# A change to a kernel

A Trainium2 kernel in raw Bass. Each change is traced through the code before it is run; then its result is given, and at the end why.

## The inputs

From the reference program:

~~~python
D_MODEL = 1024
BATCH = 1
SEQ = 512
DEPTH = 2
GRID_W = 64
CTX_LEN = 256
HEAD_DIM = 64
N_GROUPS = 4
GROUP_WIDTH = D_MODEL // N_GROUPS
MIX_WIDTH = N_GROUPS * GROUP_WIDTH
N_HEADS = GROUP_WIDTH // HEAD_DIM
N_KV_HEADS = N_HEADS // 2
KV_WIDTH = N_KV_HEADS * HEAD_DIM
WIN = 128
BLOCK = 128
NA_ROWS = 8
NA_COLS = 16
HGRN_CHUNK = 64
D_FF = 256 * ((8 * D_MODEL // 3 + 255) // 256)
CONV_W = 3
ROPE_BASE = 10000.0
ALPHA = (2 * DEPTH) ** 0.25
BETA = (8 * DEPTH) ** -0.25
EPS = 1e-6
IN_SPLIT = (GROUP_WIDTH, KV_WIDTH, KV_WIDTH,
            GROUP_WIDTH, KV_WIDTH, KV_WIDTH,
            GROUP_WIDTH, GROUP_WIDTH, GROUP_WIDTH, GROUP_WIDTH, GROUP_WIDTH,
            GROUP_WIDTH, GROUP_WIDTH, GROUP_WIDTH)
IN_WIDTH = sum(IN_SPLIT)
kernel_name = 'hybrid_parallel_groups_dit_block'
_drawn_inputs = setup_inputs
def setup_inputs(seed: int = 0) -> dict:
    key = jax.random.key(seed)
    ks = jax.random.split(key, 19)
    f32 = jnp.float32
    nrm = lambda k, shape, s: jax.random.normal(k, shape, f32) * s
    return {
        'x': nrm(ks[0], (BATCH, SEQ, D_MODEL), 1.0),
        'c': nrm(ks[1], (BATCH, D_MODEL), 1.0),
        'ctx': nrm(ks[2], (BATCH, CTX_LEN, D_MODEL), 1.0),
        'c_ctx': nrm(ks[3], (D_MODEL,), 1.0),
        'w_mod': nrm(ks[4], (DEPTH, D_MODEL, 6 * D_MODEL), 0.5 * D_MODEL ** -0.5),
        'b_mod': nrm(ks[5], (DEPTH, 6 * D_MODEL), 0.02),
        'w_in': nrm(ks[6], (DEPTH, D_MODEL, IN_WIDTH), D_MODEL ** -0.5),
        'w_out': nrm(ks[7], (DEPTH, MIX_WIDTH, D_MODEL), BETA * MIX_WIDTH ** -0.5),
        'ln_g': 1.0 + nrm(ks[8], (DEPTH, 2, D_MODEL), 0.02),
        'ln_b': nrm(ks[9], (DEPTH, 2, D_MODEL), 0.02),
        'attn_sink': nrm(ks[10], (DEPTH, N_HEADS), 1.0),
        'qk_norm': 1.0 + nrm(ks[11], (DEPTH, 2, HEAD_DIM), 0.02),
        'hgrn_lb_logits': nrm(ks[12], (2, DEPTH, GROUP_WIDTH), 1.0),
        'hgrn_onorm': 1.0 + nrm(ks[13], (DEPTH, GROUP_WIDTH), 0.02),
        'na_rpb': nrm(ks[14], (DEPTH, N_HEADS, 2 * NA_ROWS - 1, 2 * NA_COLS - 1), 0.1),
        'ffn_w_up': nrm(ks[15], (DEPTH, D_MODEL, 2 * D_FF), D_MODEL ** -0.5),
        'ffn_conv_w': nrm(ks[16], (DEPTH, CONV_W, 2 * D_FF), CONV_W ** -0.5),
        'ffn_conv_b': nrm(ks[17], (DEPTH, 2 * D_FF), 0.02),
        'ffn_w_down': nrm(ks[18], (DEPTH, D_FF, D_MODEL), BETA * D_FF ** -0.5),
    }
def setup_inputs(seed=0):
    import zlib
    import numpy as np
    out = dict(_drawn_inputs(seed))
    spreads = {}
    factors = {'ctx': 6.257,
     'c_ctx': 2.754,
     'b_mod': 5.721,
     'attn_sink': 64.0,
     'qk_norm': 8.0,
     'hgrn_lb_logits': 8.0,
     'hgrn_onorm': 47.695,
     'na_rpb': 64.0,
     'ffn_conv_b': 8.0}
    for name, (base, spread) in spreads.items():
        noise = np.random.default_rng([zlib.crc32(name.encode()), seed]).standard_normal(out[name].shape)
        drawn = base * np.exp(spread * noise) if base else spread * noise
        out[name] = jnp.asarray(drawn.astype(out[name].dtype))
    for name, factor in factors.items():
        out[name] = (out[name] * factor).astype(out[name].dtype)
    return out
~~~

## The kernel

This version passes the check below. Parts that the changes do not touch are left out, as marked.

~~~python
import concourse.bass as bass
from concourse import mybir
from contextlib import ExitStack
import math
D_MODEL, SEQ, CTX, DEPTH = 1024, 512, 256, 2
P = 128
KT = D_MODEL // P
TOK = SEQ + CTX
NLT, NCT = SEQ // P, CTX // P
NT = NLT + NCT
HEADS, HD = 4, 64
D_FF = 256 * ((8 * D_MODEL // 3 + 255) // 256)
FT = D_FF // P
ALPHA = (2 * DEPTH) ** 0.25
EPS = 1e-6
SCALE = HD ** -0.5
NEG = -1e30
LEVELS = 7
GRID_W, NA_ROWS, NA_COLS = 64, 8, 16
# ... lines 20 to 25 stand in the diff
IN_ORDER = (QC, GC, IC, FCF, FCB, QA, KVA, QB, KVB, QD, KD, VD)
FEATURE = (QC, FCF, FCB, QD, KD)
LATENT_ONLY = (QA, QB, QC, GC, QD)
OWN_SLOTS = 9
MOD_FIRST = 8
def weight_stream():
    s = [("mod", 0, i, 0) for i in range(MOD_FIRST)]
    for l in range(DEPTH):
        extra = list(range(MOD_FIRST, 24)) if l == 0 else []
        for n, i in enumerate(IN_ORDER):
            s.append(("in", l, i, 0))
            for _ in range(2):
                if extra:
                    s.append(("mod", 0, extra.pop(0), 0))
        assert not extra
        s += [("out", l, n, g) for n in range(2) for g in range(KT // KDN)]
        nxt = list(range(24)) if l + 1 < DEPTH else []
        for j in range(FT):
            s.append(("up", l, j, 0))
            for _ in range(2 if j < 2 else 1):
                if nxt:
                    s.append(("mod", l + 1, nxt.pop(0), 0))
        assert not nxt
# ... lines 49 to 52 left out
def hybrid_backbone(nc, weights, x, ctx_in, consts, masks, params, bias_d, ln_rows, out):
# ... lines 54 to 56 left out
    def sb(name, cols, dt=f32):
        return stack.enter_context(nc.sbuf_tensor(name, [P, cols], dt))
    def sem(name):
        return stack.enter_context(nc.semaphore(name))
    with stack:
# ... lines 62 to 64 left out
        W = sb("W", 9984)
        WR = sb("WR", RING * SLOT)
        CN = sb("CN", 1024)
        MK = sb("MK", 2 * LEVELS * 64, u8)
# ... lines 69 to 71 left out
        ST = sb("ST", 4 * 32 + 64 + 64)
        PS = [stack.enter_context(nc.psum_tensor(f"PS{i}", [P, 1024], f32)) for i in range(4)]
        def bank(n, cols=512):
            return PS[n // 2][:, (n % 2) * 512:(n % 2) * 512 + cols]
# ... lines 76 to 79 left out
        cq, ci = uview(0, 2, TOK), uview(1536, NT, 256)
# ... lines 81 to 87 left out
        ident = CN[:, 0:128]
# ... lines 89 to 91 left out
        mk4 = MK[:, :].rearrange("p (d m t) -> p d m t", d=2, m=LEVELS)
# ... lines 93 to 115 left out
        EX = [W[:, i * 1152:(i + 1) * 1152].rearrange("p (e t) -> p e t", e=9) for i in range(2)]
        QE = [W[:, 2304 + i * 1024:2304 + (i + 1) * 1024] for i in range(2)]
        QL = [q[:, P:].rearrange("p (m h t) -> p m h t", m=LEVELS, h=2) for q in QE]
        KE = [W[:, 4352 + i * 1024:4352 + (i + 1) * 1024].rearrange("p (e t) -> p e t", e=8) for i in range(2)]
        YB = [W[:, 6400 + i * 256:6400 + (i + 1) * 256] for i in range(2)]
        QK = [W[:, 6912 + i * 128:6912 + (i + 1) * 128] for i in range(2)]
        KB = [W[:, 7424 + i * 128:7424 + (i + 1) * 128] for i in range(4)]
        CB = [W[:, 7936 + i * 128:7936 + (i + 1) * 128] for i in range(2)]
        AT = [[W[:, 8192 + (2 * d + i) * 256:8192 + (2 * d + i + 1) * 256].rearrange("p (h t) -> p h t", h=2)
               for i in range(2)] for d in range(2)]
        SS = W[:, 9216:9728].rearrange("p (d b v) -> p d b v", d=2, b=2)
        KDT = [W[:, 9728 + i * 128:9728 + (i + 1) * 128] for i in range(2)]
        osq = W[:, 0:1536]
        PB = [W[:, i * 768:(i + 1) * 768] for i in range(3)]
        PT = [W[:, 2304 + i * 768:2304 + (i + 1) * 768] for i in range(2)]
        OB = [W[:, 3840 + i * 256:3840 + (i + 1) * 256] for i in range(2)]
# ... lines 132 to 137 left out
        DEC = ST[:, 216:220]
# ... lines 139 to 151 left out
        dve_step = sem("dve_step")
# ... lines 153 to 170 left out
        subs = sem("subs")
        expd = sem("expd")
        qe = sem("qe")
        ke = sem("ke")
        maps = sem("maps")
        kdt = sem("kdt")
        kd_in = sem("kd_in")
        atd = sem("atd")
# ... lines 179 to 181 left out
        s_new = sem("s_new")
# ... lines 183 to 322 left out
        for l in range(DEPTH):
            au = atts_of[l]
            first_item = len(flat)
            for i in range(len(au) + LAG + 3):
# ... lines 327 to 336 left out
                for it in its:
                    o = Job()
                    o.kind, o.a, o.lo, o.hi, o.eng = it
                    if o.eng == "act":
# ... lines 341 to 358 left out
        for key in STREAM:
            if key[0] == "up":
                for half in range(2):
                    u = Job()
                    u.kind, u.l, u.j, u.half, u.key = "up", key[1], key[2], half, key
# ... lines 364 to 412 left out
                        n_read += 1
                        release["down" if i else "out", l, n, g] = (slot_read, n_read)
                    else:
                        release["down" if i else "out", l, n, g] = (
                            acc_sum, 2 * tiles_before[m] + (n + 1) * tiles(l))
        def wait_all(eng, *pairs):
            for s, v in pairs:
                if v > 0:
                    eng.wait_ge(s, v)
        def att_end(l):
            return len([a for a in atts if a.l <= l])
        def unit_end(l):
            us = [u for u in units if u.l <= l]
# ... lines 426 to 439 stand in the diff
            for dst, src in ((PR[:, 0:1248], params), (CN[:, :], consts), (W[:, 0:2 * LEVELS * 64], masks)):
                sp.dma_start(dst, src).then_inc(consts_in, 16)
            sp.dma_start(h3[:, 0:NLT, :], x.rearrange("(t p) d -> p t d", p=P)).then_inc(h_in, 16)
            sp.dma_start(h3[:, NLT:NT, :], ctx_in.rearrange("(t p) d -> p t d", p=P)).then_inc(h_in, 16)
            for n, key in enumerate(STREAM):
                if n >= RING:
                    sp.wait_ge(*release[STREAM[n - RING]])
                half = key[0] == "down" and key[3] == DN_GROUPS - 1 and FT % KDN
                cols = (FT % KDN) * 512 if half else SLOT
                sp.dma_start(ring[:, n % RING, 0:cols], weights[n, :, 0:cols]).then_inc(w_arrived[n % RING], 16)
        @block.tensor
        def _(pe):
            def slot(key):
# ... lines 453 to 455 left out
            def mod_products(wk, b):
                for jj in range(2):
                    for k in range(KT):
                        mm = pe.matmul(bank(b)[:, 2 * jj:2 * jj + 2], wk[:, k, jj * P:(jj + 1) * P], scv[:, k, :],
                                       start=(k == 0), stop=(k == KT - 1))
                mm.then_inc(mod_sum, 1)
            def mod_sums(mac, out4):
                pe.wait_ge(mac_done, mac)
                for jj in range(2):
                    for v in range(2):
                        mm = pe.matmul(out4[:, 2 * jj + v:2 * jj + v + 1], macc[:, mac % 2, v, jj * P:(jj + 1) * P], ones,
                                       start=True, stop=True)
                mm.then_inc(mod_sum, 1)
# ... lines 469 to 472 left out
            def transposes(m):
# ... lines 474 to 477 left out
                for k in range(KT):
# ... lines 479 to 481 left out
                    for t in range(NLT):
                        if m > 0 and k == 0:
                            pe.wait_ge(ln_done, tiles_before[m - 1] + t + 1)
                        mm = pe.transpose(bank(k % 2)[:, t * P:(t + 1) * P], h3[:, t, k * P:(k + 1) * P], ident)
                    mm.then_inc(tp_lat, 1)
                if with_ctx:
                    for k in range(KT):
# ... lines 489 to 493 left out
                        for t in range(NCT):
                            mm = pe.transpose(bank(2 + k % 2)[:, t * P:(t + 1) * P],
                                              h3[:, NLT + t, k * P:(k + 1) * P], ident)
                        mm.then_inc(tp_ctx, 1)
# ... lines 498 to 501 left out
            def projections(l, js):
                for j in js:
                    if j.kind == "mod":
                        pe.wait_ge(mod_done, MOD_FIRST + j.mac - 1)
                        mod_sums(j.mac, bank(5))
# ... lines 507 to 512 left out
                    if j.kind == "feat":
                        lo, hi = (0, SEQ) if j.b == 0 else (SEQ, TOK)
                        for k in range(KT):
                            mm = pe.matmul(bank(j.bank)[:, 0:hi - lo], wk[:, k, j.a * P:(j.a + 1) * P],
                                           x3[:, k, lo:hi], start=(k == 0), stop=(k == KT - 1))
                    else:
                        for i in range(2):
                            t = 2 * j.a + i
                            for k in range(KT):
                                mm = pe.matmul(bank(j.bank)[:, i * 256:(i + 1) * 256], x3[:, k, t * P:(t + 1) * P],
                                               wk[:, k, :], start=(k == 0), stop=(k == KT - 1))
                    mm.then_inc(job_sum, 1)
                    for q in j.turns:
# ... lines 526 to 528 left out
                        tb = bank(6 + q.r % 2)
                        r3 = rot[:, q.r % 3, :].rearrange("p (i c) -> p i c", i=2)
                        if q.slot in (QA, QB):
                            for g in range(2):
                                for i in range(2):
                                    mm = pe.transpose(tb[:, g * 256 + i * P:g * 256 + (i + 1) * P],
                                                      r3[:, i, g * P:(g + 1) * P], ident)
                        else:
                            for i in range(2):
                                mm = pe.transpose(tb[:, i * P:(i + 1) * P], r3[:, i, 0:P], ident)
                        mm.then_inc(rot_tp, 1)
            def hgrn(l):
                us = units_of[l]
                wait_all(pe, (mod_done, own_of[l][-1].after[1]), (qk_in, max(j.r for j in jobs_of[l] if j.rope) + 1))
# ... lines 543 to 561 stand in the diff
                        ob = bank(7)
                        pe.wait_ge(atd, u.no + 1)
                        if u.no >= 1:
                            pe.wait_ge(o_out, u.no)
                        if u.step >= 1:
                            prev = [w for w in us if w.d == u.d and w.b == u.b and w.step == u.step - 1][0]
                            pe.wait_ge(s_new, prev.ns + 1)
                        pe.matmul(ob[:, P:P + 2], QK[u.g % 2], sel, start=True, stop=True)
                        for hh in range(2):
                            oh = ob[:, hh * 64:(hh + 1) * 64]
                            pe.matmul(oh, QE[u.g % 2][:, 0:P], SS[:, u.d, u.b, hh * 64:(hh + 1) * 64],
                                      start=True, stop=False)
                            mm = pe.matmul(oh, AT[u.d][u.no % 2][:, hh, :], vslice[:, hh * 64:(hh + 1) * 64],
                                           start=False, stop=True)
# ... lines 576 to 589 stand in the diff
                n = 0
                for b in range(2):
                    for lo, hi in ((0, NLT), (NLT, tiles(l))):
                        if hi > lo:
                            for t in range(lo, hi):
                                mm = pe.transpose(bank(n)[:, (t - lo) * P:(t - lo + 1) * P],
                                                  cz[0][:, b, t * P:(t + 1) * P], ident)
                            mm.then_inc(ro_tp, 1)
                            n += 1
            def attention(l):
                au = atts_of[l]
                pe.wait_ge(ro_in, ro_parts(l + 1))
                pe.wait_ge(s_new, unit_end(l)[2])
                pe.wait_ge(o_out, unit_end(l)[1])
                def scores(a):
                    n = a.g
                    sbk = PS[n % 2]
# ... lines 607 to 616 left out
                def turn(o):
                    if o.prev:
                        wait_all(pe, (pt_act, o.prev[0]), (pt_dve, o.prev[1]))
                    tb = bank(4 + o.n % 2)
                    if o.kind == "p":
                        pe.wait_ge(ex, o.a.g + 1)
                        for i in range(o.lo, o.hi):
                            mm = pe.transpose(tb[:, (i - o.lo) * P:(i - o.lo + 1) * P],
                                              PB[o.a.g % 3][:, i * P:(i + 1) * P], ident)
                    else:
                        pe.wait_ge(o_norm, o.a.quad + 1)
                        for i in range(2):
                            mm = pe.transpose(tb[:, i * P:(i + 1) * P], OB[o.a.quad % 2][:, i * P:(i + 1) * P], ident)
                    mm.then_inc(p_tp, 1)
                def values(a):
                    if a.h == 0 and a.quad - atts_of[l][0].quad >= 2:
                        pe.wait_ge(o_norm, a.quad - 1)
                    last = a.p_items[-1]
                    wait_all(pe, (pt_act, last.done[0]), (pt_dve, last.done[1]))
                    ob = bank(6 + a.quad % 2)[:, a.h * 64:(a.h + 1) * 64]
                    vc = slice(a.h * 64, a.h * 64 + 64) if a.grp == "D" else slice((a.h // 2) * 64, (a.h // 2) * 64 + 64)
                    for i, kt in enumerate(a.keys):
                        mm = pe.matmul(ob, PT[a.g % 2][:, i * P:(i + 1) * P], vv[a.grp][:, kt, vc],
                                       start=(i == 0), stop=(i == len(a.keys) - 1))
                    mm.then_inc(o_pv, 1)
# ... lines 642 to 652 left out
            def spread_gates(m):
# ... lines 654 to 660 left out
                for v in range(2 if has_ctx(l) else 1):
                    for hf in range(2):
                        for k in range(4):
                            col = mod3[:, l, (16 if i == 0 else 40) + hf * 4 + k, v:v + 1]
                            mm = pe.matmul(bank(2 * v + hf)[:, k * P:(k + 1) * P], col.broadcast_to([P, P]), ident,
                                           start=True, stop=True)
                        mm.then_inc(ga_sum, 1)
            def residual_products(m):
# ... lines 669 to 671 left out
                def product(job, t, wk, k):
                    return pe.matmul(bank((job + 4) % 8), src[:, k, t * P:(t + 1) * P], wk[:, k % KDN, :],
# ... lines 674 to 681 left out
                for n in range(2):
                    together = 1 if n == 0 else 2
                    for g in range(groups - together):
                        wk = weights_of(n, g)
                        for t in range(tiles(l)):
# ... lines 687 to 689 left out
                            for k in range(g * KDN, g * KDN + KDN):
                                mm = product(job, t, wk, k)
                        mm.then_inc(slot_read, 1)
                    last = [(g, weights_of(n, g)) for g in range(groups - together, groups)]
                    for t in range(tiles(l)):
# ... lines 695 to 697 left out
                        for g, wk in last:
                            for k in range(g * KDN, min(g * KDN + KDN, total)):
                                mm = product(job, t, wk, k)
                        mm.then_inc(acc_sum, 1)
            def ffn_up(l):
                us = ups_of[l]
                for u in us:
                    if u.kind == "up" and u.half == 0:
# ... lines 706 to 708 left out
                    if u.kind == "mod":
                        mod_sums(u.mac, PS[u.pos])
                        continue
                    wk = ws.rearrange("p (k h c) -> p k h c", k=KT, h=2)
                    for lo, hi in ((0, SEQ), (SEQ, TOK)) if has_ctx(l) else ((0, SEQ),):
                        for k in range(KT):
                            mm = pe.matmul(PS[u.pos][:, lo:hi], wk[:, k, u.half, :], x3[:, k, lo:hi],
                                           start=(k == 0), stop=(k == KT - 1))
                    mm.then_inc(up_sum, 1)
# ... lines 718 to 731 left out
        def _(act):
            steps = [0]
            def step(ins):
                steps[0] += 1
                ins.then_inc(act_step, 1)
                act.wait_ge(act_step, steps[0])
            act.wait_ge(consts_in, 48)
            act.activation(SC[:, 0:16], cvec, ACT.Silu).then_inc(sc_ready, 1)
            act.wait_ge(dve_step, 2)
            act.activation(cexp[:, 8:16], cexp[:, 0:8], ACT.Exp).then_inc(e_lb, 1)
            def modulate_latent(m):
                l, j0, _ = stages[m]
                act.wait_ge(mod_done, MOD_FIRST if m == 0 else mods_done(l))
                for k in range(KT):
                    act.wait_ge(tp_lat, KT * m + k + 1)
                    act.activation(x3[:, k, 0:SEQ], bank(k % 2), ACT.Identity, bias=mod3[:, l, j0 + k, 0:1],
                                   scale=mod3[:, l, j0 + 8 + k, 0:1]).then_inc(x_lat, 1)
            def take_projections(l, js):
                dest = {QC: lambda a: cq[:, a, :], FCF: lambda a: cz[0][:, a, :], FCB: lambda a: cz[1][:, a, :],
                        QD: lambda a: qT["D"][:, a, :]}
                tok_dest = {IC: ci, GC: cg, VD: vv["D"]}
                for j in js:
                    if j.kind != "mod":
                        act.wait_ge(job_sum, j.sum)
                        ps3 = bank(j.bank).rearrange("p (i c) -> p i c", i=2)
                        if j.slot == KD:
                            lo, hi = (0, SEQ) if j.b == 0 else (SEQ, TOK)
                            act.wait_ge(padded, l + 1)
                            for hh in range(2):
                                rows = slice(64 * hh, 64 * hh + 64)
                                ins = act.activation(kT["D"][rows, 2 * j.a + hh, lo:hi], bank(j.bank)[rows, 0:hi - lo], ACT.Copy)
                        elif j.kind == "feat":
                            lo, hi = (0, SEQ) if j.b == 0 else (SEQ, TOK)
                            func, sc = {QC: (ACT.Silu, 1.0), FCF: (ACT.Exp, -1.0), FCB: (ACT.Exp, -1.0)}.get(
                                j.slot, (ACT.Copy, 1.0))
                            ins = act.activation(dest[j.slot](j.a)[:, lo:hi], bank(j.bank)[:, 0:hi - lo], func, scale=sc)
                        elif j.rope:
                            if j.slot in (KVA, KVB):
                                v = vv["A" if j.slot == KVA else "B"]
                                act.activation(v[:, 2 * j.a:2 * j.a + 2, :], ps3[:, :, P:], ACT.Copy)
                            if j.r >= 3:
                                act.wait_ge(roped, j.r - 2)
                            ins = act.activation(raw[:, j.r % 3, :], bank(j.bank), ACT.Copy)
                        else:
                            ins = act.activation(tok_dest[j.slot][:, 2 * j.a:2 * j.a + 2, :], ps3,
                                                 ACT.Silu if j.slot == GC else ACT.Copy)
                        ins.then_inc(job_act, 1)
                    for q in j.turns:
                        act.wait_ge(rot_tp, q.r + 1)
                        grp = "A" if q.slot in (QA, KVA) else "B"
                        tb = bank(6 + q.r % 2)
                        cols = slice(q.a * 256, q.a * 256 + 256)
                        if q.slot in (QA, QB):
                            ins = act.activation(qT[grp][:, :, cols], tb.rearrange("p (g t) -> p g t", g=2), ACT.Copy)
                        else:
                            act.wait_ge(padded, l + 1)
                            for hh in range(2):
                                rows = slice(64 * hh, 64 * hh + 64)
                                ins = act.activation(kT[grp][rows, hh, cols], tb[rows, 0:256], ACT.Copy)
                        ins.then_inc(qk_in, 1)
            def hgrn(l):
                us = units_of[l]
                act.preload_act_table_set("natural_log_exp_and_others")
                for i in range(-3, len(us)):
                    if 0 <= i + 3 < len(us):
                        u = us[i + 3]
                        act.wait_ge(yk, u.g + 1)
                        act.activation(YB[u.g % 2], YB[u.g % 2], ACT.Ln).then_inc(lnr, 1)
                    if 0 <= i + 2 < len(us):
                        u = us[i + 2]
                        last = (P - 1, 0)[u.d]
                        act.wait_ge(subs, u.g + 1)
                        if u.g >= 2:
                            act.wait_ge(ke, u.g - 1)
                        if u.g >= 2 and units[u.g - 2].out:
# ... lines 807 to 825 stand in the diff
                n = 0
                for b in range(2):
                    for lo, hi in ((0, NLT), (NLT, tiles(l))):
                        if hi > lo:
                            act.wait_ge(ro_tp, ro_parts(l) + n + 1)
                            act.activation(x3[:, 4 + b, lo * P:hi * P], bank(n)[:, 0:(hi - lo) * P],
                                           ACT.Copy).then_inc(ro_in, 1)
                            n += 1
                act.dma_start(biasv, bias_d[l]).then_inc(bias_in, 16)
            def attention(l):
                au = atts_of[l]
                for i in range(len(au) + LAG + 3):
                    if i < len(au):
                        a = au[i]
                        sbk, pb = PS[a.g % 2], PB[a.g % 3]
# ... lines 841 to 846 left out
                        if a.grp == "A":
                            act.activation(s4[:, 6, a.h:a.h + 1], sinkv[:, l, a.h:a.h + 1], ACT.Exp, bias=negm)
                        if nl and a.grp != "B":
                            act.activation(pb[:, 0:nl], pb[:, 0:nl], ACT.Exp, bias=negm,
                                           accum_out=s4[:, 4, a.h:a.h + 1])
                            act.activation(pb[:, nl:nl + CTX], sbk[:, 512:768], ACT.Exp, bias=negm, scale=SCALE,
                                           accum_out=s4[:, 5, a.h:a.h + 1]).then_inc(ex, 1)
                        else:
                            act.activation(pb[:, 0:nl + CTX], sbk[:, 512 - nl:768], ACT.Exp, bias=negm, scale=SCALE,
                                           accum_out=s4[:, 4, a.h:a.h + 1]).then_inc(ex, 1)
                    for o in items_at[l, i]:
                        if o.eng != "act":
                            continue
                        act.wait_ge(p_tp, o.index + 1)
                        tb = bank(4 + o.n % 2)
                        if o.kind == "p":
                            if o.a.g - au[0].g >= 2:
                                act.wait_ge(o_pv, o.a.g - 1)
                            act.activation(PT[o.a.g % 2][:, o.lo * P:o.hi * P], tb[:, 0:(o.hi - o.lo) * P],
                                           ACT.Copy).then_inc(pt_act, 1)
                        else:
                            k0 = {"A": 0, "B": 2, "D": 6}[o.a.grp]
                            act.activation(x3[:, k0:k0 + 2, o.a.t * P:(o.a.t + 1) * P],
                                           tb[:, 0:256].rearrange("p (k t) -> p k t", k=2),
                                           ACT.Copy).then_inc(pt_act, 1)
            def gates(m):
# ... lines 873 to 875 left out
                for v in range(2 if has_ctx(l) else 1):
                    for hf in range(2):
# ... lines 878 to 880 left out
                        act.activation(gav[:, v, hf * 512:(hf + 1) * 512], bank(2 * v + hf), ACT.Copy).then_inc(ga_in, 1)
                        n += 1
            def ffn(l):
# ... lines 884 to 890 left out
                for u in ups_of[l]:
# ... lines 892 to 894 left out
                    dst = (at, vt)[u.half][jg % 2]
# ... lines 896 to 898 left out
                    jj = u.half * FT + u.j
                    act.activation(dst[:, 0:n], PS[u.pos][:, 0:n], ACT.Identity, bias=convp[:, l, 3, jj:jj + 1],
                                   scale=convp[:, l, 1, jj:jj + 1]).then_inc(base_ready, 1)
                    if u.half == 1 and u.j >= 1:
# ... lines 903 to 918 left out
        def _(dve):
            steps = [0]
            def mark(ins):
                steps[0] += 1
                ins.then_inc(dve_step, 1)
            def step(ins):
                mark(ins)
                dve.wait_ge(dve_step, steps[0])
            dve.wait_ge(consts_in, 48)
            step(dve.tensor_tensor(lbt[:, 0, :], lbl[:, 0, :], lbl[:, 1, :], ALU.max))
            step(dve.tensor_tensor(cexp[:, 0:8].rearrange("p (l e) -> p l e", l=2), lbl,
                                   lbt[:, 0:1, :].broadcast_to([P, 2, 4]), ALU.subtract))
# ... lines 931 to 944 left out
            def mod_macs(key, mac):
# ... lines 946 to 952 left out
                for k in range(KT):
# ... lines 954 to 961 left out
                    if k < KT - 1:
                        dve.wait_ge(dve_step, steps[0])
                ins.then_inc(mac_done, 1)
            step(dve.tensor_copy(MK[:, :], W[:, 0:2 * LEVELS * 64]))
            def mod_out(l, i, src):
                b = bmod[:, l, 2 * i:2 * i + 2].unsqueeze(2).broadcast_to([P, 2, 2])
                o = mod3[:, l, 2 * i:2 * i + 2, :]
                s3 = src[:, 0:4].rearrange("p (j v) -> p j v", j=2)
                if 4 <= i < 8 or 16 <= i < 20:
                    step(dve.tensor_tensor(o, s3, b, ALU.add))
                    dve.tensor_scalar(o, o, 1.0, None, ALU.add).then_inc(mod_done, 1)
                else:
                    dve.tensor_tensor(o, s3, b, ALU.add).then_inc(mod_done, 1)
            for i in range(MOD_FIRST):
                dve.wait_ge(mod_sum, i + 1)
                mod_out(0, i, bank(i))
            def modulate_context(m):
                l, j0, with_ctx = stages[m]
                if with_ctx:
                    for k in range(KT):
# ... lines 982 to 984 left out
                        dve.tensor_scalar(x3[:, k, SEQ:TOK], bank(2 + k % 2, 256), mod3[:, l, j0 + 8 + k, 1:2],
                                          mod3[:, l, j0 + k, 1:2], ALU.mult, ALU.add).then_inc(x_ctx, 1)
            def rotate(j):
# ... lines 988 to 996 left out
                if j.slot in (QB, KVB):
# ... lines 998 to 1000 left out
                    for i in range(2):
                        ins = dve.tensor_reduce(rss[:, 4 * i:4 * i + heads], ra4[:, i], AX, ALU.add)
                        mark(ins) if i == 0 else step(ins)
                    r8 = rss[:, 0:8]
                    if heads == 2:
                        for i in range(2):
                            ins = dve.tensor_scalar(rss[:, 4 * i:4 * i + 2], rss[:, 4 * i:4 * i + 2], 1.0 / HD, EPS,
                                                    ALU.mult, ALU.add)
                    else:
                        ins = dve.tensor_scalar(r8, r8, 1.0 / HD, EPS, ALU.mult, ALU.add)
# ... lines 1011 to 1013 left out
                    for i in range(2):
                        ins = dve.tensor_tensor(ra4[:, i], src4[:, i],
                                                rss[:, 8 + 4 * i:8 + 4 * i + heads].unsqueeze(2).broadcast_to([P, heads, HD]),
                                                ALU.mult)
                        mark(ins) if i == 0 else step(ins)
                    gain = qkn[:, l, 0 if j.slot == QB else 1, :].unsqueeze(1).broadcast_to([P, heads, HD])
                    plain = j.a * 2 >= NLT
                    dst = ro.rearrange("p (i h d) -> p i h d", i=2, d=HD)[:, :, 0:heads, :] if plain else src4
                    for i in range(2):
# ... lines 1023 to 1025 left out
                        elif i == 0:
                            mark(ins)
# ... lines 1028 to 1034 left out
                for i in range(2):
# ... lines 1036 to 1040 left out
                    mark(dve.tensor_tensor(a_.rearrange("p (h d) -> p h d", d=HD), s.rearrange("p (h d) -> p h d", d=HD),
                                           cosv[:, t, :].unsqueeze(1).broadcast_to([P, heads, HD]), ALU.mult))
# ... lines 1043 to 1045 left out
                    for f in range(2):
                        ins = dve.tensor_tensor(b5[:, :, :, f, :], s5[:, :, :, 1 - f, :],
                                                t5[:, :, f, :].unsqueeze(1).broadcast_to([P, heads, 2, HD // 4]), ALU.mult)
                        mark(ins)
                dve.wait_ge(dve_step, steps[0])
                v4 = lambda w: w.rearrange("p (i c) -> p i c", i=2)[:, :, 0:heads * HD]
                dve.tensor_tensor(v4(ro), v4(ra), v4(rb), ALU.add).then_inc(roped, 1)
            def project(l):
                mods = [j for j in own_of[l] if j.kind == "mod"]
                for j in own_of[l]:
# ... lines 1056 to 1058 left out
                        mods = mods[2:]
                    if j.kind == "mod":
                        dve.wait_ge(mod_sum, MOD_FIRST + j.mac)
                        mod_out(0, j.slot, bank(5))
                    elif j.is_e:
                        lo, hi = (0, SEQ) if j.b == 0 else (SEQ, TOK)
                        d = 0 if j.slot == FCF else 1
                        z = cz[d][:, j.a, lo:hi]
                        e = 2 * d + j.a
                        dve.wait_ge(job_act, j.after[0])
                        step(dve.tensor_scalar(z, z, 1.0, None, ALU.add))
                        step(dve.reciprocal(z, z))
                        dve.tensor_scalar(z, z, oml4[:, l, e:e + 1], lb4[:, l, e:e + 1], ALU.mult,
# ... lines 1072 to 1077 stand in the diff
                step(dve.memset(W[:, 2304:4352], 0.0))
                dve.memset(W[:, 8192:9728], 0.0).then_inc(zeroed, 1)
                dve.wait_ge(zeroed, l + 1)
                for i in range(-2, len(us) + 1):
                    if 0 <= i + 2 < len(us):
                        u = us[i + 2]
                        E, cb, ln = EX[u.g % 2], CB[u.g % 2], YB[u.g % 2]
                        dve.wait_ge(lnr, u.g + 1)
                        if u.g >= 2:
                            dve.wait_ge(expd, u.g - 1)
                            dve.wait_ge(ke, u.g - 1)
                            dve.wait_ge(subs, u.g)
# ... lines 1090 to 1132 stand in the diff
                        if u.out:
                            dve.wait_ge(o_sum, u.no + 1)
                            o = cz[0][:, u.b, u.t * P:(u.t + 1) * P]
                            ob = bank(7)
                            if u.no:
                                dve.wait_ge(o_out, u.no)
                            base = ob[:, 0:P]
                            if u.d == 1:
                                step(dve.tensor_tensor(o, base, o, ALU.add))
                                base = o
                            for hh in range(2):
                                c = slice(64 * hh, 64 * hh + 64)
                                ins = dve.scalar_tensor_tensor(o[:, c], ci[:, u.t, u.b * P + 64 * hh:u.b * P + 64 * hh + 64],
                                                               ob[:, P + hh:P + hh + 1], base[:, c], ALU.mult, ALU.add)
                            ins.then_inc(o_out, 1)
                        if u.state:
                            dve.wait_ge(kv_sum, u.ns + 1)
                            if u.ns >= 1:
                                dve.wait_ge(s_new, u.ns)
                            for hh in range(2):
                                rows, cols = slice(64 * hh, 64 * hh + 64), slice(64 * hh, 64 * hh + 64)
                                s = SS[rows, u.d, u.b, cols]
                                ins = dve.scalar_tensor_tensor(s, s, DEC[rows, u.g % 4:u.g % 4 + 1], bank(6)[rows, cols],
                                                               ALU.mult, ALU.add)
                            ins.then_inc(s_new, 1)
# ... lines 1158 to 1162 left out
                dve.tensor_reduce(ross[:, 0:n], osq[:, 0:n * HD].rearrange("p (n d) -> p n d", d=HD), AX,
                                  ALU.add).then_inc(ro_sq, 1)
                dve.wait_ge(ro_rstd, l + 1)
                for b in range(2):
                    ob3 = cz[0][:, b, 0:nt * P].rearrange("p (n d) -> p n d", d=HD)
                    rr = ross[:, b * 2 * nt:(b + 1) * 2 * nt].unsqueeze(2).broadcast_to([P, 2 * nt, HD])
                    ins = dve.tensor_tensor(ob3, ob3, rr, ALU.mult)
                    mark(ins) if b == 0 else step(ins)
                for b in range(2):
                    obt = cz[0][:, b, 0:nt * P].rearrange("p (t c) -> p t c", c=P)
                    on = onorm[:, l, b * P:(b + 1) * P].unsqueeze(1).broadcast_to([P, nt, P])
                    ins = dve.tensor_tensor(obt, obt, on, ALU.mult)
                    mark(ins) if b == 0 else step(ins)
# ... lines 1176 to 1179 left out
            def attention(l):
                au = atts_of[l]
                for i in range(len(au) + LAG + 3):
                    if i < len(au):
                        a = au[i]
                        sbk, pb = PS[a.g % 2], PB[a.g % 3]
# ... lines 1186 to 1196 left out
                        if nl and a.grp != "B":
                            if i >= 3:
                                dve.wait_ge(p_tp, au[i - 3].p_items[-1].index + 1)
                            mark(dve.tensor_reduce(m1, sbk[:, 512:768], AX, ALU.max))
                            if a.grp == "A":
                                at0 = P * (1 - (a.t - a.lo))
                                add = amask[:, at0:at0 + nl]
                            else:
                                e0 = 64 * (6 - 2 * a.t)
                                add = biasv[:, a.h, e0:e0 + nl]
                            step(dve.tensor_tensor_reduce(pb[:, 0:nl], sbk[:, 0:nl], add, SCALE, NEG * 8, ALU.add, ALU.max, m2))
# ... lines 1208 to 1220 left out
                    for o in items_at[l, i]:
                        if o.eng == "dve":
# ... lines 1223 to 1225 left out
                            dve.tensor_copy(PT[o.a.g % 2][:, o.lo * P:o.hi * P],
                                            bank(4 + o.n % 2)[:, 0:(o.hi - o.lo) * P]).then_inc(pt_dve, 1)
                    if LAG + 1 <= i < len(au) + LAG + 1 and au[i - LAG - 1].h == HEADS - 1:
# ... lines 1229 to 1233 left out
                        if a.hi > a.lo and a.grp != "B":
                            step(dve.tensor_tensor(den, den, s4[:, 5, :], ALU.add))
# ... lines 1236 to 1244 left out
            def residual(m):
                l, i = res[m]
                nt, tb = tiles(l), tiles_before[m]
                def normalise(t):
# ... lines 1249 to 1252 left out
                    dve.scalar_tensor_tensor(h3[:, t, :], h3[:, t, :], b[:, 14:15], lnp[:, 1024:2048], ALU.mult,
                                             ALU.add).then_inc(ln_done, 1)
# ... lines 1255 to 1277 left out
            def ffn(l):
                segs = ((0, SEQ), (SEQ, TOK)) if has_ctx(l) else ((0, SEQ),)
                mods = [u for u in ups_of[l] if u.kind == "mod"]
                for u in ups_of[l]:
# ... lines 1282 to 1298 left out
                    dve.wait_ge(dve_step, steps[0])
# ... lines 1300 to 1314 left out
        def _(pool):
            steps = [0]
            def step(ins):
                steps[0] += 1
                ins.then_inc(pool_step, 1)
                pool.wait_ge(pool_step, steps[0])
# ... lines 1321 to 1332 left out
            def hgrn(l):
                us = units_of[l]
                pool.wait_ge(e_in, e_end[l])
                for i in range(-3, len(us)):
                    if 0 <= i + 3 < len(us):
# ... lines 1338 to 1340 left out
                        if u.g >= 2:
                            pool.wait_ge(subs, u.g - 1)
                        if u.g >= 4:
                            pool.wait_ge(ke, u.g - 3)
# ... lines 1345 to 1347 left out
                        pool.tensor_scalar(KB[u.g % 4], f, -1.0, 1.0, ALU.mult, ALU.add).then_inc(yk, 1)
                    if 0 <= i + 1 < len(us):
                        u = us[i + 1]
                        pool.wait_ge(expd, u.g + 1)
                        pool.wait_ge(yk, u.g + 1)
                        if u.g >= 2:
                            w = units[u.g - 2]
                            if w.out:
                                pool.wait_ge(o_sum, w.no + 1)
                            if w.state:
                                pool.wait_ge(kdt, w.ns + 1)
# ... lines 1359 to 1361 left out
                        pool.tensor_tensor(KE[u.g % 2][:, lo:8, :], EX[u.g % 2][:, 1 + lo:9, :],
                                           KB[u.g % 4].unsqueeze(1).broadcast_to([P, 8 - lo, P]), ALU.mult).then_inc(ke, 1)
# ... lines 1364 to 1397 left out
def constants():
# ... lines 1399 to 1408 left out
    rows = lambda a: a.reshape(NLT, P, HD).transpose(1, 0, 2).reshape(P, -1)
# ... lines 1410 to 1420 left out
def kernel(x, c, ctx, c_ctx, w_mod, b_mod, w_in, w_out, ln_g, ln_b, attn_sink, qk_norm, hgrn_lb_logits,
# ... lines 1422 to 1450 left out
    bias = np.full((DEPTH, 2, GRID_W, HEADS, BIAS_ROWS, GRID_W), NEG, f)
# ... lines 1452 to 1456 left out
    bias = bias.reshape(DEPTH, P, HEADS, BIAS_ROWS * GRID_W)
# ... lines 1458 to 1468 left out
~~~

## The check

Each version is built for the chip and then run in the instruction-level simulator with its race detector on. The run must end, and the outputs must be finite and agree with the reference within bounds. A version can fail by a data race, a semaphore race, a deadlock, NaN or inf, wrong values, a read of memory that it has not written, or a refusal by the build. The simulator fills memory that was never written with NaN and refuses most reads of bytes that still belong to an earlier tile. The race detector takes semaphore waits and drains, with what follows from them, as order. Queue order serves between TensorE's matmuls and transposes, except in the row-tile case below; on another engine it does not order a compute instruction's write after an earlier compute instruction's read, whatever the distance. It also counts as data races, when nothing orders them, two engines on one PSUM bank and 32-partition quadrant, reads included; two matmuls from different row tiles of one tiling mode into one bank and quadrant; and two Pool instructions in which different Q7 cores both read or both write the same 16 partitions, the cores being counted from each operand's start partition. A wait on an engine's compute instruction covers its earlier compute instructions. Most reads of SBUF or PSUM bytes last written under another tensor's name are refused, padding included.

## Change 1, to the kernel above

~~~diff
--- before.py
+++ after.py
@@ -20,6 +20,7 @@
 BIAS_ROWS = 2 * NA_ROWS - 2
 SLOT = 2048
 RING = 3
+ACT_LEVELS = 2
 KDN = 4
 DN_GROUPS = -(-FT // KDN)
 QA, KVA, QB, KVB, QC, IC, FCF, FCB, GC, QD, KD, VD = range(12)
@@ -426,14 +427,8 @@
             return len(us), sum(u.out for u in us), sum(u.state for u in us)
         def mods_done(l):
             return 24 * (l + 1)
-        def later_queries(eng, u, hh):
-            rows = slice(64 * hh, 64 * hh + 64)
-            for m in range(LEVELS):
-                later = lambda a: a.rearrange("p (n f t) -> p n f t", f=2, t=P >> (m + 1))[:, :, 1 - u.d, :]
-                ins = eng.tensor_tensor(QL[u.g % 2][rows, m, hh, :].rearrange("p (n t) -> p n t", t=P >> (m + 1)),
-                                        later(EX[u.g % 2][rows, 1 + m, :]),
-                                        later(cq[rows, u.b, u.t * P:(u.t + 1) * P]), ALU.mult)
-            return ins
+        def turned(u):
+            return PS[1 + u.g % 2][:, LEVELS * P:(LEVELS + 1) * P]
         block = stack.enter_context(nc.Block())
         @block.sync
         def _(sp):
@@ -543,19 +538,13 @@
                 def score_maps(u):
                     par = u.g % 2
                     pe.wait_ge(qe, u.no + 1)
-                    pe.wait_ge(ke, u.g + 1)
-                    if u.no >= 2:
-                        pe.wait_ge(atd, u.no - 1)
                     pe.wait_ge(zeroed, l + 1)
                     for m in range(LEVELS):
-                        mm = pe.matmul(PS[1 + u.no % 2][:, m * P:(m + 1) * P], KE[par][:, m, :],
+                        mm = pe.matmul(PS[1 + par][:, m * P:(m + 1) * P], KE[par][:, m, :],
                                        QL[par][:, m, :, :].rearrange("p h t -> p (h t)"), start=True, stop=True)
                     mm.then_inc(maps, 1)
                 def turn_keys(u):
-                    pe.wait_ge(ke, u.g + 1)
-                    if u.ns >= 1:
-                        pe.wait_ge(s_new, u.ns)
-                    pe.transpose(bank(6)[:, 0:P], KE[u.g % 2][:, 7, :], ident).then_inc(kdt, 1)
+                    pe.transpose(turned(u), KE[u.g % 2][:, 7, :], ident).then_inc(kdt, 1)
                 def outputs(u):
                     vslice = ci[:, u.t, u.b * P:(u.b + 1) * P]
                     if u.out:
@@ -576,14 +565,24 @@
                         mm.then_inc(o_sum, 1)
                     if u.state:
                         pe.wait_ge(kd_in, u.ns + 1)
+                        if u.ns >= 1:
+                            pe.wait_ge(s_new, u.ns)
                         pe.matmul(bank(6)[:, 0:P], KDT[u.ns % 2], vslice, start=True, stop=True).then_inc(kv_sum, 1)
                 for i in range(len(us) + 1):
-                    if i < len(us) and us[i].out:
-                        score_maps(us[i])
+                    if i < len(us):
+                        u = us[i]
+                        pe.wait_ge(ke, u.g + 1)
+                        if i >= 2:
+                            if us[i - 2].out:
+                                pe.wait_ge(atd, us[i - 2].no + 1)
+                            if us[i - 2].state:
+                                pe.wait_ge(kd_in, us[i - 2].ns + 1)
+                        if u.state:
+                            turn_keys(u)
+                        if u.out:
+                            score_maps(u)
                     if i >= 1:
                         outputs(us[i - 1])
-                    if i < len(us) and us[i].state:
-                        turn_keys(us[i])
                     projections(l, beside[l, i])
                 pe.wait_ge(ro_out, l + 1)
                 pe.wait_ge(job_act, jobs_of[l][-1].after[0])
@@ -807,19 +806,25 @@
                             act.wait_ge(qe, units[u.g - 2].no + 1)
                         if u.ns >= 4:
                             act.wait_ge(s_new, u.ns - 3)
-                        E = EX[u.g % 2]
+                        E, cb = EX[u.g % 2], CB[u.g % 2]
                         if u.out:
-                            step(act.activation(E[:, 1:8, :], E[:, 1:8, :], ACT.Abs))
-                        act.activation(E[:, 0, :], CB[u.g % 2], ACT.Exp)
-                        act.activation(DEC[:, u.g % 4:u.g % 4 + 1], CB[u.g % 2][:, last:last + 1], ACT.Exp)
-                        lo = 1 if u.out else 8
-                        act.activation(E[:, lo:9, :], E[:, lo:9, :], ACT.Exp, scale=-1.0).then_inc(expd, 1)
+                            for m in range(ACT_LEVELS):
+                                w = P >> m
+                                for n in range(P // w):
+                                    ref = n * w + w // 2 - 1 + u.d
+                                    act.activation(E[:, 1 + m, n * w:(n + 1) * w], cb[:, n * w:(n + 1) * w], ACT.Abs,
+                                                   bias=cb[:, ref:ref + 1], scale=-1.0)
+                            step(act.activation(E[:, 1 + ACT_LEVELS:8, :], E[:, 1 + ACT_LEVELS:8, :], ACT.Abs))
+                            act.activation(E[:, 0, :], cb, ACT.Exp)
+                            act.activation(E[:, 1:8, :], E[:, 1:8, :], ACT.Exp, scale=-1.0)
+                        act.activation(DEC[:, u.g % 4:u.g % 4 + 1], cb[:, last:last + 1], ACT.Exp)
+                        act.activation(E[:, 8, :], cb, ACT.Exp, bias=cb[:, last:last + 1], scale=-1.0).then_inc(expd, 1)
                     if i >= 0 and us[i].state:
                         u = us[i]
                         act.wait_ge(kdt, u.ns + 1)
                         if u.ns >= 2:
                             act.wait_ge(kv_sum, u.ns - 1)
-                        act.activation(KDT[u.ns % 2], bank(6)[:, 0:P], ACT.Copy).then_inc(kd_in, 1)
+                        act.activation(KDT[u.ns % 2], turned(u), ACT.Copy).then_inc(kd_in, 1)
                     take_projections(l, beside.get((l, i - 1), []))
                 for i in (len(us) - 1, len(us)):
                     take_projections(l, beside[l, i])
@@ -1072,6 +1077,8 @@
                                           ALU.add).then_inc(e_in, 1)
                     elif j.rope:
                         rotate(j)
+            def later(a, u, w):
+                return a.rearrange("p (n f t) -> p n f t", f=2, t=w)[:, :, 1 - u.d, :]
             def hgrn(l):
                 us = units_of[l]
                 dve.wait_ge(rot_tp, max(j.r for j in jobs_of[l] if j.rope) + 1)
@@ -1090,43 +1097,60 @@
                             if units[u.g - 2].out:
                                 dve.wait_ge(qe, units[u.g - 2].no + 1)
                         r = slice(None, None, 1 - 2 * u.d)
-                        step(dve.tensor_tensor_scan(cb[:, r], ln[:, 0:P][:, r], ln[:, P:2 * P][:, r], 0.0, ALU.add, ALU.add))
-                        if u.out:
-                            for m in range(LEVELS):
+                        scan = dve.tensor_tensor_scan(cb[:, r], ln[:, 0:P][:, r], ln[:, P:2 * P][:, r], 0.0,
+                                                      ALU.add, ALU.add)
+                        if not u.out:
+                            scan.then_inc(subs, 1)
+                        else:
+                            step(scan)
+                            for m in range(ACT_LEVELS, LEVELS):
                                 half = P >> (m + 1)
                                 ref = half - 1 + u.d
                                 c3 = cb.rearrange("p (n w) -> p n w", w=2 * half)
-                                dve.tensor_tensor(E[:, 1 + m, :].rearrange("p (n w) -> p n w", w=2 * half), c3,
-                                                  c3[:, :, ref:ref + 1].broadcast_to([P, P // (2 * half), 2 * half]),
-                                                  ALU.subtract)
-                        last = (P - 1, 0)[u.d]
-                        dve.tensor_tensor(E[:, 8, :], cb, cb[:, last:last + 1].broadcast_to([P, P]),
-                                          ALU.subtract).then_inc(subs, 1)
-                    if 0 <= i + 1 < len(us) and us[i + 1].out:
-                        u = us[i + 1]
+                                ins = dve.tensor_tensor(E[:, 1 + m, :].rearrange("p (n w) -> p n w", w=2 * half), c3,
+                                                        c3[:, :, ref:ref + 1].broadcast_to([P, P // (2 * half), 2 * half]),
+                                                        ALU.subtract)
+                            ins.then_inc(subs, 1)
+                    nxt = us[i + 1] if 0 <= i + 1 < len(us) and us[i + 1].out else None
+                    cur = us[i] if 0 <= i < len(us) and us[i].out else None
+                    if nxt:
+                        u = nxt
                         dve.wait_ge(expd, u.g + 1)
                         if u.no >= 2:
                             dve.wait_ge(o_sum, u.no - 1)
                         dve.tensor_tensor(QE[u.g % 2][:, 0:P], EX[u.g % 2][:, 0, :], cq[:, u.b, u.t * P:(u.t + 1) * P],
                                           ALU.mult)
-                        for hh in range(2):
-                            ins = later_queries(dve, u, hh)
-                        ins.then_inc(qe, 1)
-                    if 0 <= i < len(us) and us[i].out:
-                        u = us[i]
+                    if cur:
+                        u = cur
                         if u.no >= 2:
                             dve.wait_ge(o_sum, u.no - 1)
                         dve.wait_ge(maps, u.no + 1)
-                        maps4 = PS[1 + u.no % 2][:, 0:LEVELS * P].rearrange("p (m h c) -> p m h c", m=LEVELS, h=2)
-                        for m in range(LEVELS):
-                            w = P >> (m + 1)
+                        maps4 = PS[1 + u.g % 2][:, 0:LEVELS * P].rearrange("p (m h c) -> p m h c", m=LEVELS, h=2)
+                    for m in range(LEVELS):
+                        w = P >> (m + 1)
+                        if nxt:
+                            for hh in range(2):
+                                rows = slice(64 * hh, 64 * hh + 64)
+                                ins = dve.tensor_tensor(
+                                    QL[nxt.g % 2][rows, m, hh, :].rearrange("p (n t) -> p n t", t=w),
+                                    later(EX[nxt.g % 2][rows, 1 + m, :], nxt, w),
+                                    later(cq[rows, nxt.b, nxt.t * P:(nxt.t + 1) * P], nxt, w), ALU.mult)
+                            if m == LEVELS - 1:
+                                ins.then_inc(qe, 1)
+                        if cur:
+                            if m >= 1:
+                                dve.wait_ge(dve_step, steps[0])
+                            if (m + 1) * P > 512 >= m * P and u.state:
+                                dve.wait_ge(kd_in, u.ns + 1)
                             dst = AT[u.d][u.no % 2].rearrange("p h (n f t) -> p h n f t", f=2, t=w)[:, :, :, 1 - u.d, :]
                             src = maps4[:, m, :, :].rearrange("p h (n t) -> p h n t", t=w)
                             msk = mk4[:, u.d, m, :].rearrange("p (n t) -> p n t", t=w).unsqueeze(1)
                             ins = dve.copy_predicated(dst, msk.broadcast_to([P, 2, 64 // w, w]), src)
                             if m < LEVELS - 1:
-                                step(ins)
-                        ins.then_inc(atd, 1)
+                                mark(ins)
+                            else:
+                                ins.then_inc(atd, 1)
+                    if cur:
                         dve.wait_ge(atd, u.no + 1)
                     if i >= 1:
                         u = us[i - 1]
~~~

### Trace

1. Hunks in order.
 - Constant `ACT_LEVELS = 2`.
 - `later_queries` goes. `turned(u)` arrives: `PS[1 + u.g % 2]` columns 896 to 1023.
 - PE `score_maps`: map tile chosen by `u.g`, not `u.no`; its `ke` and `atd` waits leave. `turn_keys` writes `turned(u)` instead of bank 6, without waits.
 - PE `outputs`: a `s_new` wait ahead of the bank 6 product. Unit loop: waits on `ke` of `us[i]` and on `atd` and `kd_in` of `us[i-2]`, then `turn_keys`, then `score_maps`.
 - ACT: levels 0 and 1 of `EX` made by Abs with a bias from `CB`; slots 0 and 8 made straight from `CB`; `KDT` copied from `turned(u)`.
 - DVE: `later` helper; five subtractions instead of seven, slot 8 dropped; query products interleaved with `copy_predicated`; a `kd_in` wait in that loop.

2. Geometry. `bank(n)` is half of `PS[n // 2]`, so PS[1] is banks 2 and 3, and PS[2] is banks 4 and 5. `LEVELS * P` is 896, so `turned` ends at 1024 and fits. Maps m=0..3 cover columns 0 to 511 (bank 2 or 4). Maps m=4..6 cover 512 to 895 (bank 3 or 5), and `turned` shares that second bank. All 128 partitions are written, so all quadrants are shared. Before the change, turned keys sat in bank 6, away from the maps.

3. Reuse of a tile by the unit two later. For `us[2]`, same parity as `us[0]`, PE waits `atd >= us[0].no + 1` and `kd_in >= us[0].ns + 1` where they apply. These cover DVE's reads of the maps and ACT's read of `turned`. They stand ahead of both the transpose and the maps. Reuse closes.

4. `start=True` on neighbours in one bank: the Trainium skill's PSUM page says `first_mm` clears written bits, not data. The maps and the transpose are single complete products, none accumulates afterwards, so earlier data in the bank survives. Closes.

5. EX written by ACT for unit g. Who still reads the old slot? The Pool product of unit g-2 is covered by `act.wait_ge(ke, u.g - 1)`. DVE's query products of g-2 are covered by `act.wait_ge(qe, units[u.g - 2].no + 1)`. `CB` is complete at `subs`: with an output, the last subtraction increments after `step(scan)`; otherwise the scan itself does. DVE overwrites `CB` two units later behind `dve.wait_ge(expd, u.g - 1)`. ACT's last increment follows all its `CB` reads. Closes.

6. Values and initialisation. For m=0, `w` is 128 and ref is 63 + d; for m=1, `w` is 64 and ref is n*64 + 31 + d. The DVE form used `half - 1 + u.d` in a block of 2*half, the same reference. Abs of ref - x equals Abs of x - ref. Slot 8 becomes exp(last - cb), equal to exp(-(cb - last)). The step on the Abs over slots 3 to 7 waits for that instruction and earlier ones, before Exp reads slots 1 to 7. Without an output, slot 8 alone is made besides DEC. The bias is a `[128,1]` SBUF operand, legal for ACTIVATE. Closes.

7. Can DVE's new order stall? In iteration i, `subs` of `us[i+2]` comes first, which frees ACT to reach its `KDT` copy of `us[i]`. `qe` of `us[i]` came in iteration i-1. So `kd_in` for `us[i]` can arrive while DVE waits at m=4: 5*128 > 512 >= 4*128, and only m=4 satisfies it. PE's `score_maps(us[i+1])` needs `qe` of `us[i+1]`, incremented at m=6 just before `atd` of `us[i]`. PE then reaches `outputs(us[i])`, which needs that `atd`. Its `s_new` wait asks for earlier state units, updated by DVE by iteration i. No cycle appears.

8. The `copy_predicated` chain into AT: each m from 1 waits on `dve_step` up to the previous mark. m=6 increments `atd` and is awaited. Order holds. DVE's reads of m=4..6 come after `kd_in`, so DVE and ACT do not share bank 3 or 5 for that unit.

9. The remaining pair on that bank: do PE's map writes and ACT's copy meet? PE issues, for a unit with both state and out:
 `pe.transpose(turned(u), KE[u.g % 2][:, 7, :], ident).then_inc(kdt, 1)`
 and then `score_maps(u)`, whose waits are `qe` and `zeroed`. Neither is `kd_in` of this unit. ACT does
 `act.wait_ge(kdt, u.ns + 1)` and `act.activation(KDT[u.ns % 2], turned(u), ACT.Copy).then_inc(kd_in, 1)`.
 `kdt` says the transpose is complete; it says nothing of the seven maps issued after it.

10. First trip, unit g=0. PE writes `turned` at PS[1] columns 896 to 1023, bank 3, and raises `kdt` to 1. It then writes m=4, 5 and 6 at columns 512, 640 and 768 of bank 3. ACT, freed at `kdt >= 1`, reads bank 3. Does another ACT wait carry `maps` of this unit? In ACT iteration 0 `subs` of unit 2 comes from DVE at the head of its iteration 0. `dve.wait_ge(maps, u.no + 1)` for unit 0 follows that increment. `qe` of unit 0 precedes the maps rather than following them. `ke` is Pool's, ahead of the maps. The projections taken in earlier ACT iterations were issued before this unit's maps. So nothing printed orders the map writes before the copy.

11. The other direction: can the copy be ordered before the maps? PE's only `kd_in` wait before `score_maps(us[i])` concerns `us[i-2]`; the one for `us[i]` is in `outputs(us[i])`, one trip later. Middle trip, g=5: PS[2], bank 5; ACT waits `subs` of g=7, incremented by DVE before it waits for the maps of g=5. On the last two trips even that `subs` wait is gone. The pair is unordered both ways on every such unit.

12. Do units with both flags exist? The unit list is left out. In `outputs`, an output with `step >= 1` waits for `prev.ns + 1` of the previous step, so earlier steps carry state. The last reading tile of a layer may lack state, and some context units may lack out. The inner `u.state` test under `cur` handles exactly a unit with both, and a multi-tile scan over the latent needs them: a latent tile must give its own output and pass state to the next tile. So they occur.

13. Does that sharing count? The columns differ (896 up against 512 to 895), but the Trainium skill's PSUM page states that collisions go by bank and 32-partition quadrant, not by address, and lists a TensorE write against a ScalarE read. The check counts it as a data race as well. Queue order on PE does not help, since ACT is another engine.

14. Remaining places. Bank 6 now has only the state product; its DVE reader is covered by the new `s_new` wait. KE's overwrite by Pool waits for `o_sum` and `kdt` of unit g-2, and `o_sum` follows that unit's maps on PE. QL is overwritten behind `o_sum >= u.no - 1`, an output two earlier, after its maps. Both close.

15. Weighing: values, initialisation and progress come out sound. The DVE wait at m=4 covers DVE against ACT on the shared bank, yet PE's m=4..6 writes against ACT's read of `turned(u)` have no order. The forecast is a PSUM bank conflict reported as a data race, at the first unit that has both state and an output.

Verdict before the run: it fails with a data race (chance of passing: 7 in 100).

### Result

The version failed with a data race.

~~~text
PsumBankConflict: PSUM bank conflict (core 0): Activation READ(PS1) and the earlier PE WRITE(PS1) both use PSUM bank 3, partitions 0-31, and nothing orders them: the earlier instruction is PE instruction #668 and engine Activation is only synchronized with PE instructions through #661.
Prior Instruction I-1141 :  PE Matmult out=[dt.float32@PS1_set+768:[[1024, 128], [1, 128]]] in=[dt.float32@W_set+3200:[[9984, 128], [1, 128]], dt.float32@W_set+5120:[[9984, 128], [1, 128]]] start_tensor_calc=True stop_tensor_calc=True tile_size=(128, 128) tile_position=(0, 0)  update:S[maps]++1
Current Instruction I-7797 : ACT Activation wait:S[kdt]>=1 out=[dt.float32@W_set+9728:[[9984, 128], [1, 128]]] in=[dt.float32@PS1_set+896:[[1024, 128], [1, 128]], 0, 1, 0] func=ActivationFunctionType.Copy  update:S[kd_in]++1
~~~

## Trying a fix

Steps 9 to 11 found this fault. ACT's copy, I-7797, reads PS1+896 behind `S[kdt]>=1`; PE's #668, I-1141, writes the m=6 map at PS1+768, the same bank 3, and the wait covers PE only through #661. `turn_keys` ahead of `score_maps` set it off. A repair must put `kdt` behind the seven maps.

~~~diff
--- before.py
+++ after.py
@@ -578,8 +578,8 @@
                             if us[i - 2].state:
                                 pe.wait_ge(kd_in, us[i - 2].ns + 1)
+                        if u.out:
+                            score_maps(u)
                         if u.state:
                             turn_keys(u)
-                        if u.out:
-                            score_maps(u)
                     if i >= 1:
                         outputs(us[i - 1])
~~~

With the maps issued first, `kdt` covers them, so ACT's copy follows every map write; DVE's m=4 to 6 reads still wait for `kd_in`, hence for the transpose too. The next writers of the tile wait for `atd` and `kd_in`. The new risk is a stall, since `kdt` now also follows `qe`; but `qe` of `us[i]` comes in DVE iteration i-1 and needs only `kd_in` of `us[i-1]`. No cycle results. A second, hidden race remains possible. Chance of passing: 88 in 100.

The patched version passed the check.

The run passed, though not on a chip. The swap is a cure and keeps the change; the copy gives up its overlap with the seven maps. "A repair must put `kdt` behind the seven maps" is false: ACT could wait for `maps` before its copy, a place no run tested. "needs only `kd_in` of `us[i-1]`" is false too: `qe` also stands behind `expd`, `o_sum` and `maps` waits.

## Why change 1 failed

The deciding rule is the check's: two engines on one PSUM bank and quadrant, disjoint columns included. Before the change, `turn_keys` wrote `bank(6)`, away from the maps' banks 2 to 5. The patch leans on matmuls completing in program order, as the Trainium skill's TensorE page states.

A chip is exposed too: the PSUM page reports status 1004 and mostly wrong read data for a TensorE write meeting a ScalarE read.

The trace in hindsight. The forecast was right. Steps 9 and 10 decided it and hold, down to bank 3 and `kdt` at 1. Step 12 inferred from left-out unit lists that units with both output and state exist; the message settles that for the first unit with state, where the `kdt` copy and the seventh matmul after #661 meet in PS1. Step 14's closing of `QL` on "an output two earlier" also rests on the left-out unit order, because `QL` is chosen by `u.g` while the wait counts `u.no`; the patched version keeps those lines and passes. The trace named no second fault, and none showed. The stall doubt of step 7 is not settled by the failing run, but the patched version leaves the DVE and ACT order alone and ends its run.

To carry over. When a result moves into the spare columns of a PSUM bank that other instructions also use, check that each access by another engine to that bank and quadrant is ordered before or after the read. The semaphore of the TensorE write that made the data covers that write and the earlier ones, not the writes issued after it.
